# A change to a kernel

A Trainium2 kernel in raw Bass. Each change is traced through the code before it is run; then its result is given, and at the end why.

## The inputs

From the reference program:

~~~python
D_MODEL = 1024
BATCH = 1
SEQ = 1024
DEPTH = 1
PLE_DIM = 256
D_POOL = D_MODEL // 2
POOL_WINDOWS = (2, 4, 8, 16)
N_POOL_GROUPS = len(POOL_WINDOWS)
POOL_GROUP_DIM = D_POOL // N_POOL_GROUPS
SB_HEADS = 8
SB_HEAD_DIM = 64
D_SB = SB_HEADS * SB_HEAD_DIM
Q_BLOCK = 128
D_FF = ((8 * D_MODEL // 3 + 255) // 256) * 256
D_IN = D_POOL + 3 * D_SB + 2 * D_MODEL
RMS_EPS = 1e-6
ML_H = 4
ML_HD = D_MODEL // 8
ML_W = ML_H * ML_HD
ML_CONV = 4
ML_CHUNK = 64
ATT_H = 8
ATT_KV = 2
ATT_HD = 64
ATT_W = ATT_H * ATT_HD
WINDOW = 128
ATT_BLOCK = WINDOW
ROPE_THETA = 10000.0
MIX_W = ML_W + ATT_W
IN_COLS = 4 * ML_W + 2 * ML_H + ATT_W + 2 * ATT_KV * ATT_HD
D_FF_2 = 2816
FFN_CONV = 3
N_MOD = 6
_drawn_inputs = setup_inputs
def setup_inputs(seed=0):
    out = dict(first_inputs(seed))
    for name, value in second_inputs(seed + 1).items():
        if name != "x":
            out[name + "_2"] = value
    return out
def setup_inputs(seed=0):
    import zlib
    import numpy as np
    out = dict(_drawn_inputs(seed))
    spreads = {}
    factors = {'norm_mix': 4.479,
     'pool_scale': 6.354,
     'norm_ffn': 4.471,
     'norm_ple': 200.0,
     'norm_final': 2.759,
     'pre_mix_g_2': 3.991,
     'ml_conv_b_2': 64.0,
     'ml_i_b_2': 200.0,
     'ml_norm_g_2': 24.983,
     'attn_sinks_2': 51.912,
     'attn_norm_g_2': 15.416,
     'post_mix_g_2': 10.343,
     'pre_ffn_g_2': 2.919,
     'ffn_conv_b_2': 7.697,
     'post_ffn_g_2': 11.192}
    for name, (base, spread) in spreads.items():
        noise = np.random.default_rng([zlib.crc32(name.encode()), seed]).standard_normal(out[name].shape)
        drawn = base * np.exp(spread * noise) if base else spread * noise
        out[name] = __import__('jax').numpy.asarray(drawn.astype(out[name].dtype))
    for name, factor in factors.items():
        out[name] = (out[name] * factor).astype(out[name].dtype)
    return out
~~~

## The kernel

This version passes the check below. Parts that the changes do not touch are left out, as marked.

~~~python
from contextlib import ExitStack
import numpy as np
import concourse.bass as bass
from concourse import mybir
F32 = mybir.dt.float32
F32R = mybir.dt.float32r
BF16 = mybir.dt.bfloat16
ACT = mybir.ActivationFunctionType
ALU = mybir.AluOpType
AX = mybir.AxisListType
P = 128
T = 1024
D = 1024
KD = D // P
NB = T // P
HALF = 512
# ... lines 17 to 20 left out
D_SB = 512
# ... lines 22 to 24 left out
ML_H, ML_D = 4, 128
ML_CONV = 4
# ... lines 27 to 32 left out
def _columns():
    at = 0
    for name, n in (
        ("norm_mix", KD), ("norm_ffn", KD), ("norm_ple", KD), ("norm_final", KD), ("pool_scale", 4),
        ("pre_mix_g", KD), ("ml_conv_w", ML_CONV * 8), ("ml_conv_b", 8), ("gate_b", 1), ("ml_norm_g", ML_H),
# ... lines 38 to 58 left out
    half = AT_DIM // 2
# ... lines 60 to 75 left out
SHARED = {name: place for place, names in {
# ... lines 77 to 81 left out
    "y_scaled": ("y_first", "y_scaled2"),
    "gate_sig": ("c_silu", "emb", "pg_sig", "silu", "g_sig", "gelu"),
    "vg_out": ("vg_raw",),
    "prob": ("prob_t_a", "sink_exp", "o_scale"),
    "mixed_hi": ("ya_hi", "pl_hi"),
    "ffn_hi": ("p_hi", "hid_hi", "ffn_in"),
    "ml_act": ("ml_inv", "num_sq", "inter_out", "k_tok", "d", "h_early"),
    "consts_v": ("eps", "mask", "band"),
    "ffn_lo": ("p_lo", "hid_lo"),
    "mixed_lo": ("ya_lo", "pl_lo"),
    "modulation": ("ada", "mod", "gain"),
    "gating_v": ("gate", "gate_scaled", "up", "pg", "pg_emb", "g_a", "g_b"),
    "ml_small": ("ml_ss_scaled", "ml_scale", "ml_den"),
    "at_small": ("o_den", "row_max", "at_max", "sink", "neg_max", "prob_t", "o_tok", "o_normed", "o_out"),
    "u_steps": ("u_sum", "u_mean", "u_zero", "u", "u_centred", "pooled"),
    "branches": ("by_a", "by_b", "merged"),
    "rotated": ("rot_sin", "q_at", "k_both"),
    "tap": ("conv_zero", "ffn_zero", "conv", "ffn_conv", "ffn_prod", "early_gated"),
    "normed_sum": ("y_normed", "x_final", "y_add"),
    "normed_sum_g": ("y_normed_g", "x_mid_g", "x_out_g"),
}.items() for name in names}
class Signals:
    def __init__(self, nc, stack, known):
        self.nc, self.stack, self.known = nc, stack, known
# ... lines 106 to 113 left out
    def of(self, name, key, by=1):
        place, sem = self.sem(name)
        self.value[place] += by
        assert (name, key) not in self.at, (name, key)
        self.at[name, key] = self.value[place]
        return sem, by
class Await:
    def __init__(self, signals, engine):
        self.signals, self.engine, self.past = signals, engine, {}
    def wait_ge(self, name, key):
        place, sem = self.signals.sem(name)
        known = self.signals.known
        value = known[name, key] if known else 1
        if self.past.get(place, 0) < value:
            self.past[place] = value
            self.engine.wait_ge(sem, value)
    def own(self, name):
        place, sem = self.signals.sem(name)
        value = self.signals.value[place]
        if self.past.get(place, 0) < value:
            self.past[place] = value
            self.engine.wait_ge(sem, value)
class Pairs:
    def __init__(self, mem):
        self.mem, self.n, self.place, self.emptied = mem, 0, {}, [()] * 4
    def take(self, use, emptied):
# ... lines 140 to 142 left out
        before, self.emptied[i] = self.emptied[i], emptied
        return before
    def begin(self, n, emptied):
        self.n, self.emptied = n, list(emptied)
# ... lines 147 to 197 left out
        for g, par, before in ((1, 0, False), (1, 0, True), (1, 1, False), (1, 1, True), (0, 0, False), (0, 1, False)):
# ... lines 199 to 201 left out
CHUNKS = mixing_chunks()
PER_PAIR = len(CHUNKS) // 4
# ... lines 204 to 206 left out
    return max(i for i, (j, par, g, before, _, first, _) in enumerate(CHUNKS) if fits(j, par, g, first // 4))
def quad_where(fits):
    return max(q for q, (j, par, g, _) in enumerate(QUADS) if fits(j, par, g))
# ... lines 210 to 212 left out
def two_blocks(nc, io, known=None):
    with ExitStack() as ctx:
        S = Signals(nc, ctx, known)
# ... lines 216 to 234 left out
        psum = ctx.enter_context(nc.psum_tensor("psum_mem", [P, 8, HALF], F32))
        pairs = Pairs(psum)
        first = ExitStack()
# ... lines 238 to 288 left out
        CP = ML_CONV - 1
        ml = ExitStack()
        v_ml = sb_in(ml, "v_ml", [P, NB, ML_H, W1])
        qk = sb_in(ml, "qk_ml", [P, 2 * ML_H, CP + T])
        q_ml = [qk[:, h, CP:] for h in range(ML_H)]
        k_ml = [qk[:, ML_H + h, CP:] for h in range(ML_H)]
# ... lines 295 to 318 left out
        o_out = [sb_in(at, f"o_out{i}", [P, 4, P]) for i in range(2)]
# ... lines 320 to 322 left out
        sig_o = [sb_in(ml, f"sig_o{i}", [P, T]) for i in range(ML_H)]
# ... lines 324 to 326 left out
        k_tok = [sb_in(ml, f"k_tok{i}", [P, ML_H, P]) for i in range(2)]
        v_weighted = [sb_in(ml, f"v_weighted{i}", [P, ML_H, W1]) for i in range(2)]
        num = [sb_in(ml, f"num{i}", [P, ML_H, W1]) for i in range(2)]
        num_sq = sb_in(ml, "num_sq", [P, ML_H, P])
        h_norm = [sb_in(ml, f"h_norm{i}", [P, ML_H, P]) for i in range(2)]
        ml_small = [sb_in(ml, f"ml_small{i}", [P, 4, ML_H]) for i in range(2)]
        ml.close()
        GATES = 16
        BESIDE = (GATES,) + tuple(range(16))
# ... lines 336 to 341 stand in the diff
        y = sb_in(ys, "y_mem", [P, KD, T])
        with ExitStack() as xs:
# ... lines 344 to 356 left out
        def vec(name, i=0, n=1):
            return vecs[:, VEC[name] + i:VEC[name] + i + n]
# ... lines 359 to 362 left out
        def block_of(b):
            return slice(b * P, (b + 1) * P)
        def bank(b):
            return psum[:, b, :]
        carried = {i for i, (_, _, g, before, _, _, _) in enumerate(CHUNKS) if g == 1 and not before}
# ... lines 368 to 371 left out
        at_end = {
            "first": [("inv", ("a", 1, "square")), ("inv_v", ("a", 1)), ("sum", ("a", 1)), ("row_v", ("a", 5))],
            "attn": [("y", len(SUMS) - 1), ("weight_lo", LAST), ("mixed", len(QUADS) - 1)],
        }
        def tensor(e):
# ... lines 377 to 385 left out
            def project(use, n, rhs, emptied, blocks=range(KD)):
                for event in pairs.take(use, emptied):
                    w.wait_ge(*event)
                i = n % 2
                for at, b in enumerate(blocks):
                    high, low = w_hi[:, i, block_of(b)], w_lo[:, i, block_of(b)]
# ... lines 392 to 415 left out
            def sum_partitions(stage, row, emptied):
# ... lines 417 to 419 left out
                for half in range(NH):
                    e.matmul(pairs.half(use, half), const("ones"), row[:, half_of(half)], start=True, stop=True,
                             skip_group_check=True).then_inc(*S.of("sum", (stage, half)))
            def turn(out, in_, rows=P):
                ident = consts[0:rows, CONST["ident"]:CONST["ident"] + rows]
                return e.transpose(out, in_, ident)
# ... lines 426 to 463 left out
            def score(i):
                j, par, g, before, n, first, blocks = CHUNKS[i]
# ... lines 466 to 515 left out
            for i in range(len(CHUNKS) + MIX_AFTER + 4):
                j, step = divmod(i, PER_PAIR)
# ... lines 518 to 620 left out
            for event in pairs.take(use, (("v_at", 0),)):
                w.wait_ge(*event)
            w.wait_ge("v_at_raw", 0)
# ... lines 624 to 629 stand in the diff
                for s in BESIDE:
                    n = take("w_gates" if s == GATES else "w_ml")
# ... lines 632 to 643 stand in the diff
                        w.wait_ge("w_hi", n)
                        for k in (k0, k0 + 1):
                            high, low, cols = w_hi[:, i, block_of(k)], w_lo[:, i, block_of(k)], half_of(half)
# ... lines 647 to 651 left out
                            made = e.matmul(bank(6 + half), low, h_hi[:, k, cols], start=False, stop=k == KD - 1,
                                            skip_group_check=True)
# ... lines 654 to 660 stand in the diff
            def attend_scores(n, g):
                first = P if n == 0 else 0
                k0, width = (n - 1) * P + first, 2 * P - first
# ... lines 664 to 668 left out
                for i in range(HG // 2):
                    cols = slice(i * 2 * P, i * 2 * P + width)
                    for b in range(2):
# ... lines 672 to 674 left out
                        e.matmul(bank(b)[:, cols], q_at[h // 2][rows, block_of(n)], k_both[g][rows, k0:k0 + width],
                                 start=True, stop=False, skip_group_check=True)
                    for b in range(2):
                        made = e.matmul(bank(b)[:, cols], ident_bf[:, :], band_bf[:, first:2 * P], start=False, stop=True,
# ... lines 679 to 681 left out
            def attend_mix(n, g, filler):
                first = P if n == 0 else 0
                k0, width = (n - 1) * P + first, 2 * P - first
                kbs = range(width // P)
                for hp in range(HG // 2):
# ... lines 687 to 692 left out
                    for hh in range(2):
                        w.wait_ge("prob", (n, g, 2 * hp + hh))
                        for kb in kbs:
                            made = turn(bank(b)[:, hh * 2 * P + kb * P:hh * 2 * P + (kb + 1) * P],
                                        prob[g][2 * hp + hh][:, block_of(kb)])
# ... lines 698 to 703 left out
                    for hh in range(2):
                        h = g * HG + 2 * hp + hh
                        for kb in kbs:
                            vb = (k0 // P + kb) * P + g * AT_DIM
                            made = e.matmul(bank(4)[:, h * AT_DIM:(h + 1) * AT_DIM],
                                            prob_t[hp][:, hh * 2 * P + kb * P:hh * 2 * P + (kb + 1) * P],
                                            v_at[:, vb:vb + AT_DIM], start=kb == 0, stop=kb == kbs[-1],
# ... lines 711 to 718 stand in the diff
                made.then_inc(*S.of("o_turned", n))
            filler = beside_steps()
# ... lines 721 to 726 left out
            for at_step, (n, g) in enumerate(steps):
# ... lines 728 to 736 left out
            for _ in range(STEPS_BETWEEN // 2):
# ... lines 738 to 742 left out
            for i, row in enumerate((3, 6, 1, 0)):
# ... lines 744 to 746 left out
            for _ in range(STEPS_BETWEEN // 2):
                next(filler)
            def four(name, c, first_bank, lhs, rhs):
                for h in range(ML_H):
                    made = e.matmul(bank(first_bank + h // 2)[:, (h % 2) * W1:(h % 2 + 1) * W1], lhs(h), rhs(h),
                                    start=True, stop=True, skip_group_check=True)
# ... lines 753 to 759 stand in the diff
                else:
                    w.wait_ge("prob", (NB - 1, 1, 2))
                for h in range(ML_H):
                    w.wait_ge("qk_ml", h)
                    w.wait_ge("qk_ml", 4 + h)
                    made = e.matmul(bank(0)[:, block_of(h)], k_ml[h][:, block_of(c)], q_ml[h][:, block_of(c)],
# ... lines 766 to 772 stand in the diff
                    w.wait_ge("o_out", NB - 1)
                for h in range(ML_H):
                    made = turn(bank(5)[:, block_of(h)], k_ml[h][:, block_of(c)])
                made.then_inc(*S.of("k_turned", c))
            def chunk_sums(c):
# ... lines 778 to 786 left out
                four("inter", c, 1, lambda h: q_ml[h][:, block_of(c)], lambda h: state[:, h, :])
                w.wait_ge("k_tok", c)
                w.wait_ge("v_weighted", c)
                four("next", c, 3, lambda h: k_tok[c % 2][:, h, :], lambda h: v_weighted[c % 2][:, h, :])
# ... lines 791 to 794 left out
                for s in range(8, 12):
                    for half in range(NH):
                        w.wait_ge("vg_out", (s, half))
                w.wait_ge("inter_out", (c, ML_H - 1))
                four("intra", c, 1, lambda h: p_tile[c % 2][:, h, :], lambda h: v_ml[:, c, h, :])
            def chunk_out(c):
# ... lines 801 to 807 stand in the diff
                made.then_inc(*S.of("h_turned", c))
            order = (4, 5, 6, 7, 0, 1, 2, 3)
# ... lines 810 to 821 left out
            pairs.begin(231, [(("p_tile", 7), ("num", (7, 0))), (("num", (7, 1)), ("state", (7, 1))),
                              (("state", (7, 3)), ("h_gated", (7, 3))), (("vg_out", (15, 1)),)])
# ... lines 824 to 837 left out
            use = ("sum", "mid")
# ... lines 839 to 842 left out
            for k in range(KD):
                w.wait_ge("square", ("mid", k))
                for half in range(NH):
                    e.matmul(pairs.half(use, half), const("ones"), tmp[:, (k + 1) % 2, half_of(half)], start=k == 0,
                             stop=k == KD - 1, skip_group_check=True).then_inc(*S.of("sum", ("mid", k, half)))
# ... lines 848 to 863 left out
        def scalar(e):
            w = Await(S, e)
            taken, done = [0], [0]
            def ahead(n):
                while done[0] < min(taken[0] + n, len(units)):
# ... lines 869 to 874 left out
                    e.copy(w_hi[:, i, 0:width], w_raw[:, i, 0:width]).then_inc(*S.of("w_hi", c))
# ... lines 876 to 880 left out
            def square(stage, k, out, in_, scale=1.0):
                e.activation(out, in_, ACT.Square, bias=0.0, scale=scale).then_inc(*S.of("square", (stage, k)))
            def inverse(stage, row, t, sums=None, eps=0):
                logarithms()
                for half in range(NH):
                    cols = half_of(half)
                    r = row[:, cols]
                    w.wait_ge("sum", (stage, half) if sums is None else (stage, sums, half))
                    e.activation(r, pairs.half(("sum", stage), half), ACT.Ln, bias=eps_col[:, eps:eps + 1],
                                 scale=1.0 / D).then_inc(*S.of("inv", (stage, half, "ln")))
                    w.own("inv")
                    e.activation(r, r, ACT.Exp, bias=0.0, scale=-0.5).then_inc(*S.of("inv", (stage, half, "exp")))
                    w.own("inv")
                    e.activation(t[:, cols], r, ACT.Square, bias=0.0,
                                 scale=(0.5 / D) ** 0.5).then_inc(*S.of("inv", (stage, half, "square")))
# ... lines 896 to 898 left out
            for k in range(KD):
                w.wait_ge(f"in_x{k}", "first")
                e.activation(h_hi[:, k, :], x_first[:, k, :], ACT.Copy, bias=0.0,
                             scale=vec("norm_mix", k)).then_inc(*S.of("h_hi", ("a", k)))
# ... lines 903 to 913 left out
            def cut_q(j, half, par):
# ... lines 915 to 918 left out
                e.copy(q_both[par][rows, cols], tmp[rows, 0, cols]).then_inc(*S.of("q_hi", (j, half, par)))
            def cut_k(j, half, par):
# ... lines 921 to 924 left out
                e.copy(k_twice[par][rows, cols], tmp[rows, 1, cols]).then_inc(*S.of("k_hi", (j, half, par)))
# ... lines 926 to 950 left out
            for i in range(len(CHUNKS) + MIX_AFTER + 5):
                j, step = divmod(i, PER_PAIR)
# ... lines 953 to 956 left out
                if i < len(CHUNKS):
# ... lines 958 to 962 left out
                    e.activation(fail[i % 2][:, HALF - width:HALF], z, ACT.Sigmoid, bias=0.0,
                                 scale=-1.0).then_inc(*S.of("fail", i))
                    if i >= 4:
                        w.wait_ge("weight_turned", i - 4)
                    e.activation(beta[i % 4][:, 0:width], z, ACT.Sigmoid, bias=0.0,
                                 scale=1.0).then_inc(*S.of("beta", i))
# ... lines 969 to 978 left out
                if i in carried:
                    n, first = CHUNKS[i][4], HALF - CHUNKS[i][6] * P
# ... lines 981 to 1019 left out
            for m in range(KD):
# ... lines 1021 to 1024 left out
                for b, name in enumerate(("g_a", "g_b")):
                    w.wait_ge(name, m)
                    g = tmp[:, b, :]
                    e.activation(g, g, ACT.Sigmoid, bias=0.0, scale=1.0).then_inc(*S.of("g_sig", (m, b)))
# ... lines 1029 to 1041 left out
            for k in range(KD):
# ... lines 1043 to 1045 left out
                e.activation(h_hi[:, k, :], x1[:, k, :], ACT.Copy, bias=0.0,
                             scale=vec("norm_ffn", k)).then_inc(*S.of("h_hi", ("ffn", k)))
            e.activation(c_silu[:, :], vec("c", 0, KD), ACT.Silu, bias=0.0, scale=1.0).then_inc(*S.of("c_silu", 0))
            for g in range(N_GROUPS + 1):
                if g < N_GROUPS:
                    for i in range(g * FFN_GROUP, (g + 1) * FFN_GROUP):
# ... lines 1052 to 1060 left out
                        e.activation(s, s, ACT.Silu, bias=0.0, scale=1.0).then_inc(*S.of("silu", i))
                        if i > 0:
                            unit()
                        if i >= KF - 2:
                            k = i - (KF - 2)
                            w.wait_ge("in_p", k)
                            e.copy(p_hi[:, k, :], tmp[:, 1, :]).then_inc(*S.of("p_hi", k))
# ... lines 1068 to 1070 left out
                        e.copy(hid_hi_a[g % 2][:, i % FFN_GROUP, :], s).then_inc(*S.of("hid_hi", ("a", i)))
                if g > 0:
                    for half in range(2):
                        unit()
                        if g == N_GROUPS:
                            for m in range(4 * half, 4 * half + 4):
                                w.wait_ge("x1", (g - 1, m))
                                w.wait_ge("full", ("up", KF - 1))
                                e.activation(h_hi[:, m, :], x1[:, m, :], ACT.Copy, bias=0.0,
                                             scale=vec("norm_ple", m)).then_inc(*S.of("h_hi", ("ple", m)))
# ... lines 1081 to 1090 left out
            for m in range(KD):
                if m % 4 == 0:
                    unit()
                    for mi in range(4):
# ... lines 1095 to 1097 left out
                        e.copy(emb[mi][:, :], pairs.whole(("pp", m + mi))).then_inc(*S.of("emb", m + mi))
# ... lines 1099 to 1105 left out
                e.activation(s, s, ACT.Sigmoid, bias=0.0, scale=1.0).then_inc(*S.of("pg_sig", m))
# ... lines 1107 to 1110 left out
                square("next", m, row2[:, :] if m == 0 else tmp[:, (at + 2) % 2, :], x1[:, m, :],
                       scale=vec("norm_final", m))
# ... lines 1113 to 1115 left out
            for k in range(KD):
                w.wait_ge("normed", ("mix2", k))
                w.wait_ge("full", ("pg", KD - 1))
                e.activation(h_hi[:, k, :], tmp[:, k % 2, :], ACT.Identity, bias=mod[:, k:k + 1],
                             scale=1.0).then_inc(*S.of("h_hi", ("mix2", k)))
            taken[0] += 2
            ahead(1)
            for k in range(KD):
                w.wait_ge(f"parked{k}", "first")
            w.wait_ge("row_parked", 0)
            w.wait_ge("h_lo", ("mix2", KD - 1))
            def rope_in_of(s):
# ... lines 1128 to 1130 left out
                e.copy(rope_in[s % 2][:, :], pairs.whole(("qk_at", s))).then_inc(*S.of("rope_in", s))
# ... lines 1132 to 1139 left out
            e.copy(tmp[:, 1, :], pairs.whole(("v_at", 0))).then_inc(*S.of("v_at_raw", 0))
            w.wait_ge("full", ("v_at", "turned"))
            e.copy(v_at[:, :], pairs.whole(("v_at", "turned"))).then_inc(*S.of("v_at", 0))
            w.wait_ge("k_both", (AT_KV - 1, 1))
            w.wait_ge("rope_cos", 4)
            def gate_steps():
                f = slice(32, 36)
                w.wait_ge("gate_v", "min")
                e.activation(gate_e[f, :], gate_e[f, :], ACT.Exp, bias=0.0, scale=1.0).then_inc(*S.of("gate_a", "exp"))
                w.own("gate_a")
                e.activation(gate_e[f, :], gate_e[f, :], ACT.Ln, bias=1.0, scale=1.0).then_inc(*S.of("gate_a", "ln"))
# ... lines 1151 to 1156 left out
                e.activation(wt, m, ACT.Exp, bias=m_old, scale=-1.0).then_inc(*S.of("gate_a", "w"))
                w.wait_ge("gate_v", "nf")
                e.activation(nf, nf, ACT.Exp, bias=0.0, scale=-1.0).then_inc(*S.of("gate_a", "nf"))
                w.wait_ge("gate_v", "shift")
                e.activation(i_, g, ACT.Exp, bias=shift_c, scale=1.0).then_inc(*S.of("gate_a", "ws"))
                e.activation(dec, shift_c, ACT.Exp, bias=m_old, scale=1.0).then_inc(*S.of("gate_a", "decay"))
                yield
            gating = gate_steps()
            def beside_out(s, half):
                b, cols = bank(6 + half), half_of(half)
                w.wait_ge("vg", (s, half))
                if s < 8:
                    e.copy(qk[:, s, CP + half * HALF:CP + (half + 1) * HALF], b).then_inc(*S.of("vg_out", (s, half)))
                elif s < 12:
                    if s < 10:
                        w.wait_ge("conv", s - 2)
                    e.copy(tmp[:, s % 2, cols], b).then_inc(*S.of("vg_raw", (s, half)))
                elif s < 16:
                    e.copy(sig_o[s - 12][:, cols], b).then_inc(*S.of("vg_out", (s, half)))
                else:
                    e.copy(gates_raw[:, cols], b[0:36, :]).then_inc(*S.of("vg_out", (s, half)))
# ... lines 1178 to 1184 stand in the diff
                    unit()
                    for step in range(KD):
                        if step in (0, 4):
                            if done:
                                beside_out(*done)
                        elif step in (2, 6) and done and 8 <= done[0] < 12:
                            values_out(*done)
                        if step == 2 and s < 8:
                            next(gating, None)
                        if step in (3, 7):
                            done = (s, step // 4)
                        yield
                beside_out(*done)
            at_scale = AT_DIM ** -0.5
            def attend_scores(n, g):
                first = P if n == 0 else 0
                width = 2 * P - first
# ... lines 1202 to 1204 left out
                e.activation(sink_e, sink_e, ACT.Exp, bias=0.0, scale=1.0).then_inc(*S.of("sink_exp", (n, g)))
                w.wait_ge("neg_max", (n, g))
                for hh in range(HG):
# ... lines 1208 to 1210 left out
                    e.activation(prob[g][hh][:, 0:width], bank(hh % 2)[:, off:off + width], ACT.Exp,
                                 bias=neg_max[:, hh:hh + 1], scale=at_scale,
                                 accum_out=row_sum[:, hh:hh + 1]).then_inc(*S.of("prob", (n, g, hh)))
            def attend_mix(n, g, filler):
# ... lines 1215 to 1220 left out
                e.copy(o3, i3).then_inc(*S.of("prob_t_a", (n, g, 1)))
                next(filler, None)
            def attend_norm(n):
# ... lines 1224 to 1229 left out
                e.activation(ssq[:, 1:2], ssq[:, 0:1], ACT.Ln, bias=eps_col[:, 0:1],
                             scale=1.0 / D_SB).then_inc(*S.of("o_scale", (n, "ln")))
                w.own("o_scale")
                e.activation(ssq[:, 2:3], ssq[:, 1:2], ACT.Exp, bias=0.0,
                             scale=-0.5).then_inc(*S.of("o_scale", n))
# ... lines 1235 to 1240 left out
            for at_step, (n, g) in enumerate(steps):
# ... lines 1242 to 1247 left out
                if g == AT_KV - 1:
                    attend_norm(n)
# ... lines 1250 to 1263 stand in the diff
                w.wait_ge("gate_cols", 0)
                w.wait_ge("d_later", c)
                for h in range(ML_H):
                    e.activation(d[:, h, :], d[:, h, :], ACT.Exp, bias=gate_cols[:, 0, h * NB + c:h * NB + c + 1],
                                 scale=1.0).then_inc(*S.of("d", (c, h)))
# ... lines 1269 to 1274 left out
            def chunk_scores(c):
# ... lines 1276 to 1278 left out
                e.activation(k_tok[c % 2][:, :, :].rearrange("p h t -> p (h t)"), bank(5), ACT.Copy, bias=0.0,
                             scale=k_scale).then_inc(*S.of("k_tok", c))
            def chunk_sums(c):
                if c >= 2:
                    w.wait_ge("h_norm", c - 2)
                for h in range(ML_H):
                    w.wait_ge("inter", (c, 1))
                    e.activation(num[c % 2][:, h, :], bank(1 + h // 2)[:, (h % 2) * W1:(h % 2 + 1) * W1], ACT.Copy,
                                 bias=0.0, scale=gate_cols[:, 1, h * NB + c:h * NB + c + 1]
                                 ).then_inc(*S.of("inter_out", (c, h)))
            def chunk_squares(c):
                ss = ml_small[c % 2][:, 2, :]
                w.wait_ge("num", (c, 1))
                for h in range(ML_H):
                    e.activation(num_sq[:, h, :], num[c % 2][:, h, 0:ML_D], ACT.Square, bias=0.0, scale=1.0,
                                 accum_out=ss[:, h:h + 1]).then_inc(*S.of("num_sq", (c, h)))
            def chunk_norm(c):
                ss = ml_small[c % 2][:, 2, :]
                w.wait_ge("ml_ss_scaled", c)
                e.activation(ss, ss, ACT.Ln, bias=eps_col[:, 0:1], scale=1.0 / ML_D).then_inc(*S.of("ml_inv", (c, "ln")))
                w.own("ml_inv")
# ... lines 1300 to 1314 stand in the diff
                w.wait_ge(f"in_o{j % 2}", j)
                w.wait_ge("vg", (15, 1))
                e.copy(h_hi[:, 4 + j, :], tmp[:, j % 2, :]).then_inc(*S.of("h_hi", ("back", j)))
            chunk_scores(0)
            for c in range(NB):
# ... lines 1320 to 1332 left out
                    weights_end(c + 2)
                if c == EARLY:
# ... lines 1335 to 1352 stand in the diff
            w.wait_ge("h_lo_g", ("ml", 7))
            w.wait_ge("h_lo", ("back", 3))
            w.wait_ge("intra", (7, 1))
            w.wait_ge("h_turned", 7)
            for m in range(KD):
# ... lines 1358 to 1365 left out
                e.activation(y[:, m, :], out, ACT.Copy, bias=0.0,
                             scale=gain[:, KD + m:KD + m + 1]).then_inc(*S.of("y_scaled", m))
# ... lines 1368 to 1372 left out
            for k in range(KD):
# ... lines 1374 to 1378 left out
                else:
                    w.wait_ge("sum", ("mid", k - 2, 1))
                square("mid", k, tmp[:, (k + 1) % 2, :], x_mid[:, k, :])
            ahead(2)
            w.wait_ge("sum", ("mid", 6, 1))
            inverse("mid", next_row, tmp[:, 1, :], sums=7)
            for k in range(KD):
                w.wait_ge("normed", ("ffn2", k))
                w.wait_ge("full", ("out2", KD - 1))
                e.activation(h_hi[:, k, :], tmp[:, k % 2, :], ACT.Identity, bias=mod[:, 3 * KD + k:3 * KD + k + 1],
                             scale=1.0).then_inc(*S.of("h_hi", ("ffn2", k)))
# ... lines 1390 to 1394 left out
            w.wait_ge("ffn_zero", 1)
            for g in range(N_GROUPS + 1):
                if g < N_GROUPS:
                    for i in range(g * FFN_GROUP, (g + 1) * FFN_GROUP):
                        for n, name in enumerate(("gate2", "up2")):
# ... lines 1400 to 1402 left out
                            if i > 0:
                                w.wait_ge("ffn_conv", (i - 1, n))
                            e.copy(ffn_in[n][:, FP:], pairs.whole((name, i))).then_inc(*S.of("ffn_in", (i, n)))
                            if n == 0:
                                s = tmp[:, i % 2, :]
                                w.wait_ge("ffn_conv", (i, 0))
                                e.activation(s, s, ACT.Gelu_apprx_tanh, bias=0.0, scale=1.0).then_inc(*S.of("gelu", i))
                        w.wait_ge("ffn_prod", i)
                        if g >= 2:
                            w.wait_ge("full", ("w_down2", g - 2, KD - 1))
                        e.copy(hid_hi_b[g % 2][:, i % FFN_GROUP, :], tmp[:, i % 2, :]).then_inc(
                            *S.of("hid_hi", ("b", i)))
                if g > 0:
                    for half in range(2):
                        unit()
                        for m in range(4 * half, 4 * half + 4):
                            if g == 1:
                                w.wait_ge("full", ("w_down2", 0, m))
                                w.wait_ge("x_mid_g" if m % 3 == 2 else "x_mid", m)
                                e.copy(y[:, m, :], pairs.whole(("w_down2", 0, m))).then_inc(*S.of("y_first", (0, m)))
                            if g == N_GROUPS:
# ... lines 1424 to 1430 left out
                                e.activation(y[:, m, :], y[:, m, :], ACT.Copy, bias=0.0,
                                             scale=gain[:, 3 * KD + m:3 * KD + m + 1]).then_inc(*S.of("y_scaled2", m))
            w.wait_ge("row_v", ("ffn2", 6))
            inverse("ffn2", norm_row, tmp[:, 1, :])
        def vector(e):
# ... lines 1436 to 1543 left out
            for i in range(len(CHUNKS) + MIX_AFTER + 5):
                j, step = divmod(i, PER_PAIR)
# ... lines 1546 to 1549 left out
                if i < len(CHUNKS):
                    before, n, width = CHUNKS[i][3], CHUNKS[i][4], CHUNKS[i][6] * P
                    first = HALF - width
# ... lines 1553 to 1834 left out
            def attend_scores(n, g):
                first = P if n == 0 else 0
# ... lines 1837 to 1886 left out
                e.tensor_scalar(dst, src[:, 0:T], weight_of(0), bias, ALU.mult, ALU.add).then_inc(*S.of("tap", (name, key, 0)))
# ... lines 1888 to 1909 left out
            def gate_steps():
                f = slice(32, 36)
                w.wait_ge("vg_out", (16, 0))
                w.wait_ge("vg_out", (16, 1))
# ... lines 1914 to 1992 left out
            w.wait_ge("o_parked0", NB - 2)
# ... lines 1994 to 2020 left out
            def chunk_sums(c):
                w.wait_ge("inter_out", (c, ML_H - 1))
# ... lines 2023 to 2027 left out
            def chunk_den(c):
# ... lines 2029 to 2033 left out
                w.own("h_norm")
# ... lines 2035 to 2042 left out
            def chunk_norm(c):
                ss, sc = (ml_small[c % 2][:, i, :] for i in (2, 3))
                w.wait_ge("num_sq", (c, ML_H - 1))
                w.own("ml_den")
                e.tensor_tensor(ss, ss, sc, ALU.mult).then_inc(*S.of("ml_ss_scaled", c))
            def chunk_scale(c):
                r, ss, sc = (ml_small[c % 2][:, i, :] for i in (1, 2, 3))
                w.wait_ge("ml_inv", c)
                e.tensor_tensor(sc, ss, r, ALU.mult).then_inc(*S.of("ml_scale", c))
                w.own("ml_scale")
                if EARLY <= c - 2:
                    w.wait_ge("h_hi", ("ml", c - 2))
                    w.wait_ge("h_lo_g", ("ml", c - 2))
                elif c >= 2:
                    w.wait_ge("h_turned", c - 2)
                e.tensor_tensor(h_norm[c % 2][:, :, :], num[c % 2][:, :, 0:ML_D],
                                sc.unsqueeze(2).to_broadcast([P, ML_H, ML_D]), ALU.mult).then_inc(*S.of("h_norm", c))
# ... lines 2060 to 2074 stand in the diff
                e.tensor_tensor(h_lo[:, 4 + j, :], tmp[:, j % 2, :], h_hi[:, 4 + j, :].bitcast(F32),
                                ALU.subtract).then_inc(*S.of("h_lo", ("back", j)))
            chunk_scores(0)
            for c in range(NB):
# ... lines 2079 to 2081 left out
                if c > 0:
                    chunk_scale(c - 1)
                chunk_sums(c)
# ... lines 2085 to 2100 stand in the diff
            w.wait_ge("h_hi", ("ml", 7))
            w.wait_ge("h_lo_g", ("ml", 7))
            for m in range(KD):
# ... lines 2104 to 2109 left out
                e.scalar_tensor_tensor(out=x_mid[:, m, :], in0=x_mid[:, m, :], scalar=vec("norm_final", m),
# ... lines 2111 to 2126 left out
            w.wait_ge("sum", ("mid", 7, 1))
# ... lines 2128 to 2131 left out
            for n in range(2):
                e.memset(ffn_in[n][:, 0:FP], 0.0).then_inc(*S.of("ffn_zero", n))
            w.own("ffn_zero")
            for g in range(N_GROUPS + 1):
                if g < N_GROUPS:
                    for i in range(g * FFN_GROUP, (g + 1) * FFN_GROUP):
                        s = tmp[:, i % 2, :]
                        for n, (c, dst) in enumerate(((i, s), (KF + i, ffn_value[:, :]))):
# ... lines 2140 to 2146 left out
                            else:
                                w.own("ffn_prod")
                            taps(ffn_in[n], dst, FFN_CONV, lambda q: vec("ffn_conv_w", 2 * KF * q + c),
# ... lines 2150 to 2152 left out
                        e.tensor_tensor(s, s, ffn_value[:, :], ALU.mult).then_inc(*S.of("ffn_prod", i))
# ... lines 2154 to 2172 left out
        def gpsimd(e):
            w = Await(S, e)
            taken, done = [0], [0]
# ... lines 2176 to 2207 left out
            for i in range(len(CHUNKS)):
                j, step = divmod(i, PER_PAIR)
# ... lines 2210 to 2338 left out
            def early_out(h):
                w.wait_ge("h_hi", ("early", h))
                e.tensor_tensor(h_lo[:, h, 0:EARLY * P], q_ml[h][:, 0:EARLY * P],
                                h_hi[:, h, 0:EARLY * P].bitcast(F32),
                                ALU.subtract).then_inc(*S.of("h_lo_g", ("early", h)))
# ... lines 2344 to 2394 left out
        def sync(e):
            w = Await(S, e)
            taken, done = [0], [0]
# ... lines 2398 to 2555 left out
            def attention_back(j):
                if j >= 2:
                    w.wait_ge("h_hi", ("back", j - 2))
                    w.wait_ge("h_lo", ("back", j - 2))
                else:
                    w.wait_ge("vg_turned", (10 + j, 1))
                e.dma_start(tmp[:, j % 2, :], io["o_park"][j]).then_inc(*S.of(f"in_o{j % 2}", j, 16))
# ... lines 2563 to 2614 left out
def stripes(w, first=0, last=None, k=KD, m=1):
# ... lines 2616 to 2681 left out
~~~

## The check

Each version is built for the chip and then run in the instruction-level simulator with its race detector on. The run must end, and the outputs must be finite and agree with the reference within bounds. A version can fail by a data race, a semaphore race, a deadlock, NaN or inf, wrong values, a read of memory that it has not written, or a refusal by the build. The simulator fills memory that was never written with NaN and refuses most reads of bytes that still belong to an earlier tile.

## Change 1, to the kernel above

~~~diff
--- before.py
+++ after.py
@@ -336,6 +336,8 @@
         def steps_beside(at_step):
             return 3 if at_step < NB else 2
         STEPS_FIRST, STEPS_BETWEEN, STEPS_CHUNK = 4, 8, 4
+        OPENED = (2, 2, 4, 5)
+        GATED_FROM = OPENED
         EARLY = 5
         FP = FFN_CONV - 1
         ys = ExitStack()
@@ -624,6 +626,7 @@
             for b in range(NB):
                 made = turn(pairs.whole(use)[:, block_of(b)], tmp[:, 1, block_of(b)])
             made.then_inc(*S.of("full", use))
+            turns = []
             def beside_steps():
                 emptied = [("v_at", 0), ("v_at", 0)]
                 to_turn = None
@@ -632,12 +635,15 @@
                     i = n % 2
                     for step in range(KD):
                         half, k0 = step // 4, 2 * (step % 4)
-                        if to_turn and step in (1, 5):
+                        if to_turn and step in (2, 6):
                             w.wait_ge("vg_raw", to_turn)
+                            if turns:
+                                w.wait_ge(*turns[-1])
                             for b in range(4):
-                                made = turn(bank(6 + to_turn[1])[:, block_of(b)],
+                                made = turn(bank(5)[:, block_of(b)],
                                             tmp[:, to_turn[0] % 2, block_of(4 * to_turn[1] + b)])
                             made.then_inc(*S.of("vg_turned", to_turn))
+                            turns.append(("vg_out", to_turn))
                             to_turn = None
                         if k0 == 0:
                             w.wait_ge(*emptied[half])
@@ -654,7 +660,7 @@
                         if k == KD - 1:
                             made.then_inc(*S.of("vg", (s, half)))
                             unit_end[n] = ("vg", (s, half))
-                            emptied[half] = ("vg_out", (s, half))
+                            emptied[half] = ("vg_raw" if 8 <= s < 12 else "vg_out", (s, half))
                             if 8 <= s < 12:
                                 to_turn = (s, half)
                         yield
@@ -711,8 +717,9 @@
                                             skip_group_check=True)
                     made.then_inc(*S.of("o_sum", (n, g, hp)))
             def attend_out(n):
-                if n > 0:
-                    w.wait_ge("o_out", n - 1)
+                if turns:
+                    w.wait_ge(*turns[-1])
+                turns.append(("o_out", n))
                 w.wait_ge("o_normed", n)
                 for j in range(4):
                     made = turn(bank(5)[:, block_of(j)], o_tok[n % 2][:, block_of(j)])
@@ -753,7 +760,11 @@
                     if h % 2:
                         made.then_inc(*S.of(name, (c, h // 2)))
             def chunk_done(c):
-                return ("h_gated", (c, ML_H - 1)) if c >= EARLY else ("h_early", c)
+                for h in range(ML_H):
+                    if c >= GATED_FROM[h]:
+                        w.wait_ge("h_gated", (c, h))
+                if c < EARLY:
+                    w.wait_ge("h_early", c)
             def chunk_scores(c):
                 if c > 0:
                     w.wait_ge("p_tile", c - 1)
@@ -766,7 +777,7 @@
                                     start=True, stop=True, skip_group_check=True)
                 made.then_inc(*S.of("ml_scores", c))
                 if c > 2:
-                    w.wait_ge(*chunk_done(c - 3))
+                    chunk_done(c - 3)
                 elif c > 0:
                     w.wait_ge("k_tok", c - 1)
                 else:
@@ -801,7 +812,7 @@
                 if c < NB - 2:
                     w.wait_ge("k_tok", c + 2)
                 else:
-                    w.wait_ge(*chunk_done(c - 1))
+                    chunk_done(c - 1)
                 w.wait_ge("h_norm", c)
                 for h in range(ML_H):
                     made = turn(bank(5)[:, block_of(h)], h_norm[c % 2][:, h, :])
@@ -1178,7 +1189,7 @@
             def values_out(s, half):
                 w.wait_ge("vg_turned", (s, half))
                 e.copy(v_ml[:, 4 * half:4 * half + 4, s - 8, 0:ML_D],
-                       bank(6 + half).rearrange("p (b d) -> p b d", b=4)).then_inc(*S.of("vg_out", (s, half)))
+                       bank(5).rearrange("p (b d) -> p b d", b=4)).then_inc(*S.of("vg_out", (s, half)))
             def beside_steps():
                 done = None
                 for s in BESIDE:
@@ -1250,14 +1261,18 @@
                 next(filler)
             for _ in gating:
                 pass
-            for s in range(8):
+            for i, s in enumerate((0, 4, 1, 5, 2, 6, 3, 7)):
                 w.wait_ge("conv", s)
                 e.activation(qk[:, s, CP:], qk[:, s, CP:], ACT.Silu, bias=0.0, scale=1.0).then_inc(*S.of("qk_ml", s))
+                if i == 4:
+                    for _ in range(STEPS_BETWEEN // 2):
+                        next(filler)
+                    w.wait_ge("o_parked0", NB - 2)
+                    w.wait_ge("o_turned", NB - 1)
+                    next(filler)
             w.wait_ge("o_parked1", NB - 1)
-            w.wait_ge("o_parked0", NB - 2)
-            w.wait_ge("o_turned", NB - 1)
             w.wait_ge("o_out", NB - 1)
-            for _ in range(STEPS_BETWEEN):
+            for _ in range(STEPS_BETWEEN // 2 - 1):
                 next(filler)
             def weights_end(c):
                 d = d_tile[c % 2]
@@ -1300,15 +1315,18 @@
                 e.activation(ss, ss, ACT.Exp, bias=0.0, scale=-0.5).then_inc(*S.of("ml_inv", c))
             def chunk_out(c):
                 if c < EARLY:
+                    h0 = sum(c >= first for first in GATED_FROM)
                     w.wait_ge("h_turned", c)
-                    e.copy(qk[:, 0:ML_H, CP + c * P:CP + (c + 1) * P],
-                           bank(5).rearrange("p (h t) -> p h t", h=ML_H)).then_inc(*S.of("h_early", c))
+                    e.copy(qk[:, h0:ML_H, CP + c * P:CP + (c + 1) * P],
+                           bank(5).rearrange("p (h t) -> p h t", h=ML_H)[:, h0:ML_H, :]).then_inc(*S.of("h_early", c))
                 else:
                     w.wait_ge("h_gated", (c, ML_H - 1))
                     w.wait_ge("vg", (15, 1))
                     e.copy(h_hi[:, 0:ML_H, block_of(c)], h_norm[c % 2][:, :, :]).then_inc(*S.of("h_hi", ("ml", c)))
             def early_out(h):
                 w.wait_ge("early_gated", h)
+                if GATED_FROM[h] < EARLY:
+                    w.wait_ge("h_gated", (EARLY - 1, h))
                 w.wait_ge("vg", (15, 1))
                 e.copy(h_hi[:, h, 0:EARLY * P], q_ml[h][:, 0:EARLY * P]).then_inc(*S.of("h_hi", ("early", h)))
             def attention_back(j):
@@ -1335,18 +1353,23 @@
                     for _ in filler:
                         pass
                     ahead(2)
+                    attention_back(0)
+                if c in OPENED:
                     w.own("vg_out")
                     for h in range(ML_H):
-                        e.activation(sig_o[h][:, :], sig_o[h][:, :], ACT.Sigmoid, bias=0.0,
-                                     scale=1.0).then_inc(*S.of("sig_o", h))
+                        if OPENED[h] == c:
+                            e.activation(sig_o[h][:, :], sig_o[h][:, :], ACT.Sigmoid, bias=0.0,
+                                         scale=1.0).then_inc(*S.of("sig_o", h))
                     logarithms()
-                    for j in range(2):
-                        attention_back(j)
                 if c == EARLY + 1:
-                    for h in range(ML_H):
+                    attention_back(1)
+                    for h in range(2):
                         early_out(h)
-                    for j in range(2, 4):
-                        attention_back(j)
+                    attention_back(2)
+                if c == EARLY + 2:
+                    for h in range(2, ML_H):
+                        early_out(h)
+                    attention_back(3)
             chunk_norm(NB - 1)
             chunk_out(NB - 1)
             w.wait_ge("state", (7, 3))
@@ -2060,15 +2083,18 @@
             def chunk_out(c):
                 w.wait_ge("h_turned", c)
                 for h in range(ML_H):
-                    w.wait_ge("sig_o", h)
-                    e.scalar_tensor_tensor(out=h_norm[c % 2][:, h, :], in0=bank(5)[:, block_of(h)],
-                                           scalar=vec("ml_norm_g", h), in1=sig_o[h][:, block_of(c)], op0=ALU.mult,
-                                           op1=ALU.mult).then_inc(*S.of("h_gated", (c, h)))
+                    if c >= GATED_FROM[h]:
+                        w.wait_ge("sig_o", h)
+                        e.scalar_tensor_tensor(out=h_norm[c % 2][:, h, :] if c >= EARLY else q_ml[h][:, block_of(c)],
+                                               in0=bank(5)[:, block_of(h)], scalar=vec("ml_norm_g", h),
+                                               in1=sig_o[h][:, block_of(c)], op0=ALU.mult,
+                                               op1=ALU.mult).then_inc(*S.of("h_gated", (c, h)))
             def early_out(h):
-                done = q_ml[h][:, 0:EARLY * P]
+                n = min(GATED_FROM[h], EARLY)
+                done = q_ml[h][:, 0:n * P]
                 w.wait_ge("sig_o", h)
-                w.wait_ge("h_early", EARLY - 1)
-                e.scalar_tensor_tensor(out=done, in0=done, scalar=vec("ml_norm_g", h), in1=sig_o[h][:, 0:EARLY * P],
+                w.wait_ge("h_early", n - 1)
+                e.scalar_tensor_tensor(out=done, in0=done, scalar=vec("ml_norm_g", h), in1=sig_o[h][:, 0:n * P],
                                        op0=ALU.mult, op1=ALU.mult).then_inc(*S.of("early_gated", h))
             def attention_back(j):
                 w.wait_ge("h_hi", ("back", j))
@@ -2085,16 +2111,17 @@
                 if c + 1 < NB:
                     chunk_scores(c + 1)
                 chunk_den(c)
-                if c > EARLY:
+                if c > 0:
                     chunk_out(c - 1)
+                for h in range(ML_H):
+                    if c == OPENED[h] + 1:
+                        early_out(h)
                 if c == EARLY + 1:
-                    for j in range(2):
-                        attention_back(j)
-                    for h in range(ML_H):
-                        early_out(h)
+                    attention_back(0)
+                    attention_back(1)
                 if c == EARLY + 2:
-                    for j in range(2, 4):
-                        attention_back(j)
+                    attention_back(2)
+                    attention_back(3)
             chunk_norm(NB - 1)
             chunk_scale(NB - 1)
             chunk_out(NB - 1)
~~~

### Trace

1. Hunks in order.
- Constants: `OPENED = (2, 2, 4, 5)` and `GATED_FROM`, one entry per head.
- Tensor `beside_steps`: value turns go to bank 5 instead of 6/7, at steps 2 and 6. A list `turns` holds the last release of bank 5. `emptied` for s 8..11 becomes `vg_raw`.
- Tensor `attend_out`: waits on `turns[-1]` and appends `("o_out", n)`.
- Tensor `chunk_done` now issues waits per head; two callers change.
- Scalar `values_out` reads bank 5.
- Scalar: the `qk_ml` order becomes 0,4,1,5,..., with filler steps inside the loop.
- Scalar `chunk_out` copies heads `h0:` only; `early_out` gains a wait.
- Scalar chunk loop: sigmoids per `OPENED`, moved `attention_back`.
- Vector `chunk_out` gates per head, into `q_ml` for c < 5; `early_out` covers `n` blocks; the loop calls change.

2. Bank 5 users on the tensor queue before the chunks are value turns (s 8..11, two halves) and `attend_out(n)`. Each waits on the previous user's reader: `vg_out` of the value turn (the scalar copy from bank 5) or `o_out` of the attention. All appends occur in the emission order of the tensor program, the generator included, so `turns[-1]` is the latest user. Whether bank 5 held an earlier pair is covered by the unit start: it waits `("v_at", 0)`, and the scalar `e.copy(v_at...)` follows the scalar copy of `pairs.whole(("v_at", 0))`, the last of bank 5's pair. Pairs are (0,1),(2,3),(4,5),(6,7) by the shape of `begin(231, ...)`. BESIDE starts with 16, 0..7, so s=8 is far later, after attention began.

3. Does the attention use bank 5 elsewhere? Scores write banks 0 and 1 and `attend_mix` sums into bank 4. Its turns write `bank(b)` with b set on left-out lines. `attend_out` writes 5. The old text also used bank 5 only with the `o_out` wait, which fits.

4. Does the scalar engine's order agree with the tensor's? Filler trips: STEPS_FIRST 4, then steps per attention step (3 while at_step < 8, else 2), giving 4 + 24 + 16 = 44 if there are 16 steps and one filler call per count, plus STEPS_BETWEEN 8 = 52. BESIDE slot 0 is s=16, slot k+1 is s=k. Step index 44 lies in slot 5 (s=4), step 4. After 52: slot 6 (s=5), step 4. So s=8 begins at index 72, in the chunk loop, with STEPS_CHUNK 4 per call. How many calls per chunk is left out.

5. That contradicts `qk_ml`, which needs all of s 0..7 projected before the chunk loop: `w.wait_ge("qk_ml", h)` in `chunk_scores(0)`. The step total per attention step must be larger, as `attend_mix` takes a filler too. If `steps_beside` counts the calls beyond those inside `attend_mix`, or is called per pair, totals differ; those lines are left out. With conv(7) needed before `qk_ml` 7, at least 72 steps, plus the `vg_out` of s=7 at step 0 of s=8, must precede. So s=8 may start about the end of attention.6. The totals needed elsewhere bound it: `intra` waits `("vg_out", (s, half))` to s=11. `values_out(11, 1)` falls at index 13·8+2 = 106, so at least 107 scalar steps precede the first `four("intra", ...)`. A count of 108 before the `qk_ml` loop fits: the four steps inside it are then 108..111, and the fifth (`next(filler)` after `o_turned`) is s=13 step 0, a `sig_o` write. The exact count is on left-out lines.

7. Who orders k turns of chunk 0 in bank 5? `chunk_scores(0)` waits `("o_out", NB - 1)` only, while the last user may now be the value turn (11,1). Suspicion: the k turn overwrites it before `values_out`. The same function earlier waits `qk_ml` for every head, and the scalar emits heads 6, 3, 7 after the four filler steps. ScalarE is strict FIFO as the Trainium skill's TensorE page states for ACT, so under the count of step 6 `qk_ml` 7 follows the read at index 106. Closed by the scalar order.

8. `emptied` as `vg_raw`: bank 6/7 is no longer written by the turn, and its only reader is `e.copy(tmp[:, s % 2, cols], b)`. Reuse of tmp by s+2 follows `values_out(s, half)`, which waited `vg_turned` on the same queue. Sound.

9. Can `attend_out` hang on `vg_out`? The scalar must reach step 2/6 without needing scores issued after that `attend_out`. Per-step filler placement is left out; nothing printed shows a cycle.

10. Chunk gating by hand, GATED_FROM (2,2,4,5). Scalar h0: c=0,1 → 0; c=2,3 → 2; c=4 → 3. Vector gates heads 0,1 at c=2,3; 0,1,2 at c=4; all from 5. Together every head of every block is covered once. `early_out`: h=0,1 at vector c=3, n=2, wait `h_early` 1; h=2 at c=5, n=4, `h_early` 3; h=3 at c=6, n=5, `h_early` 4. Blocks 0..n-1 are the scalar-copied ones. Values are complete.

11. Is `q_ml[h][:, block_of(c)]` still read when overwritten? Readers are scores(c) and inter(c) on TensorE, before h_turned(c) in its order; vector waits `("h_turned", c)`.

12. Bank 5 for c=2,3,4 is read by both engines: vector `in0=bank(5)[:, block_of(h)]` and scalar `bank(5)...[:, h0:ML_H, :]`, each after `h_turned`, vector also after `sig_o`. Nothing orders the two reads. The Trainium skill's PSUM page reports ScalarE-read with VectorE-read on one bank and quadrant as a collision on hardware. They are two reads, with no data dependence; whether the check's detector counts them is not shown. This remains the main danger.

13. Release of bank 5: `chunk_done(c-3)` in `chunk_scores(5)` is chunk 2: waits `h_gated` (2,0), (2,1) and `h_early` 2. Both readers are covered before the next write. For c=7 chunk 4: heads 0,1,2 and `h_early` 4. In `chunk_out(6)`: chunk 5, all heads.

14. Hang in the new wait? scores(5) needs vector `chunk_out(2)`, placed in vector iteration 3 after `chunk_den(3)`. If TensorE issues scores(5) before intra(3), a cycle is possible; the tensor chunk loop (lines 810 to 821) is left out, so this stays open.

15. `sig_o`: vector iteration 3 waits heads 0,1 (scalar c=2), iteration 5 head 2 (c=4), iteration 6 head 3 (c=5). Scalar needs s=13 out at c=2 (index 120), s=14 at c=4 (128). With 116 steps before the loop and four per chunk: 128 after c=2, 136 after c=4, drained at c=5. Fits.

16. Scalar `early_out` waits `early_gated` h and `h_gated` (4,h), which exist for heads 0..2; for h=3, `GATED_FROM[3] < EARLY` is false. `attention_back(2)` on scalar c=6 needs `h_lo` back 0 from vector c=6, which needs `h_hi` back 0 and 1, both emitted earlier. No cycle. At c=7, early heads 2,3 come from vector c=5 and c=6.

17. Operands: SBUF fp32 output, one PSUM tensor input, a `[P,1]` scalar; legal for VectorE. `h_gated` keys stay unique.

18. Weighing: coverage, releases and the printed order hold. The riskiest access is the shared read of bank 5 in chunks 2 to 4, with its later write closed by `chunk_done`. Two reads carry no data race, so a pass is forecast, with a bank conflict next in likelihood and a hang after it.

Verdict before the run: it passes the check (chance of passing: 62 in 100).

### Result

The version failed with a data race.

~~~text
PsumBankConflict: PSUM bank conflict (core 0): DVE READ(psum_mem) and the earlier Activation READ(psum_mem) both use PSUM bank 5, partitions 0-31, and nothing orders them: the earlier instruction is Activation instruction #1004 and engine DVE is only synchronized with Activation instructions through #1003.
Prior Instruction I-15872 : ACT TensorCopy wait:S[s_h_turned]>=3 out=[dt.float32@qk_ml_set+2313:[[8216, 128], [1027, 2], [1, 128]]] in=[dt.float32@psum_mem_set+2816:[[4096, 128], [1, 256]]]  update:S[s_ml_act]++1
Current Instruction I-18951 : DVE TensorScalarPtr wait:S[s_sig_o]>=1 out=[dt.float32@qk_ml_set+259:[[8216, 128], [1, 128]]] in=[dt.float32@psum_mem_set+2560:[[4096, 128], [1, 128]], dt.float32@vecs_set+85:[[357, 128], [1, 1]], dt.float32@sig_o0_set+256:[[1024, 128], [1, 128]]] op0=AluOpType.mult reverse0=False op1=AluOpType.mult reverse1=False apply_transpose=False is_tensor_scalar_addr=False is_scalar_tensor_tensor=True is_tensor_tensor_scan=False negate_second_output=False  update:S[s_h_gated]++1
~~~

## Trying a fix

Step 12 found this. The Activation copy waiting `s_h_turned` >= 3 is chunk 2's `h_early` copy; the DVE line is its head 0 gating. Both read bank 5. Chunks 3 and 4 repeat it. VectorE must wait for `("h_early", c)`, which scalar never delays for this gating.

~~~diff
--- before.py
+++ after.py
@@ -2083,4 +2083,6 @@
             def chunk_out(c):
                 w.wait_ge("h_turned", c)
+                if min(GATED_FROM) <= c < EARLY:
+                    w.wait_ge("h_early", c)
                 for h in range(ML_H):
                     if c >= GATED_FROM[h]:
~~~

In chunks 2, 3 and 4 the gating now follows the scalar copy, so the two readers of bank 5 are ordered; from chunk 5 on scalar reads `h_norm` instead. `chunk_done` still covers both readers before the next write. The new wait could close a cycle only if scalar needed later vector work before its `chunk_out`, which is unlikely. The larger risk is a second fault in the bank 5 value turns or the filler order, hidden so far. Chance of passing: 83 in 100.

The patched version passed the check.

The run confirms that ordering vector's gating after `h_early` closes the conflict in chunks 2, 3 and 4 without a deadlock; the patched version was not run on a chip. The patch cures the fault and keeps the gating per head. It gives up the overlap of the two reads of bank 5. "from chunk 5 on scalar reads `h_norm` instead" holds for `chunk_out`: scalar's `k_tok` activation still reads `bank(5)`. Calling a cycle "unlikely" rested on left-out lines.

## Why change 1 failed

The rule that decides the case is in the Trainium skill's PSUM page: two engines must not access one PSUM bank and quadrant at the same time, reads against reads included, even in disjoint columns. Before the change each chunk's turned heads had one reader: ACT below `EARLY`, DVE from `EARLY` on. A chip would be harmed if the reads overlap: the page measures this pair raising `PSUM_COLLISION`, with wrong data.

The trace in hindsight. Step 12 left its finding open: "whether the check's detector counts them is not shown". Step 18 then concluded "Two reads carry no data race", which assumes that a conflict needs a write. The result counts this bank conflict as a data race, and the PSUM page that step 12 itself used counts reads against reads. With "Nothing orders the two reads" already established, a failure was the sounder forecast.

Step 13 is right that `chunk_done` covers both readers, but that orders them only before the next TensorE write, not against each other.

Step 4's placing of s=8 in the chunk loop was false, as step 5 found from `qk_ml`. Of the later step numbers, these recount correctly: (11, 1) leaves at 106 and s = 13 at 120. The possible hangs left open in steps 9 and 14 did not occur in the patched version, which leaves those waits as they were and adds one on vector.

To carry over. When a change splits the evacuation of one PSUM bank and quadrant between ScalarE and VectorE, look for a wait, or a chain of waits, that puts one reader after the other. Disjoint columns and a shared wait on the producing TensorE instruction do not order them.
